# A change to a kernel

A Trainium2 kernel in raw Bass. Each change is traced through the code before it is run; then its result is given, and at the end why.

## The inputs

From the reference program:

~~~python
D_MODEL = 1024
BATCH = 1
SEQ = 512
DEPTH = 1
DEC_BATCH = 1
DEC_SEQ = 32
PAST_LEN = 256
CHUNK = 64
D_CONV = D_MODEL // 2
CONV_A_W = 3
D_SSD = D_MODEL // 2
SSD_HEAD_DIM = 64
SSD_HEADS = D_SSD // SSD_HEAD_DIM
SSD_GROUPS = 2
SSD_HPG = SSD_HEADS // SSD_GROUPS
SSD_STATE = 128
SSD_CONV_W = 4
XBC_DIM = D_SSD + 2 * SSD_GROUPS * SSD_STATE
IN_SIZES = (D_CONV, D_CONV, D_CONV, D_SSD, XBC_DIM, SSD_HEADS)
IN_DIM = sum(IN_SIZES)
D_MIX = D_CONV + D_SSD
N_MEM = 256
MEM_HEADS = 4
MEM_HEAD_DIM = D_MODEL // MEM_HEADS
D_ATT = MEM_HEADS * MEM_HEAD_DIM
PEER_HEADS = 8
N_KEYS = 128
N_EXPERTS = N_KEYS * N_KEYS
PEER_TOPK = 16
PEER_DK = 256
PEER_DK_HALF = PEER_DK // 2
PEER_BLOCK = 128
EPS = 1e-6
kernel_name = "hybrid_stream_conv_ssd_peer_step"
~~~

The reference program's inputs, by name, type and shape:

~~~text
x_prompt: float32 [1, 512, 1024]
x_sample: float32 [1, 32, 1024]
mem_prompt: float32 [1, 256, 1024]
cache_conv_a: float32 [1, 1, 2, 512]
cache_conv_ssd: float32 [1, 1, 3, 1024]
state_ssd: float32 [1, 1, 8, 64, 128]
cache_mem_k: float32 [1, 1, 256, 4, 256]
cache_mem_v: float32 [1, 1, 256, 4, 256]
ln_mix_w: float32 [1, 1024]
w_in: float32 [1, 1024, 3080]
conv_a_w: float32 [1, 3, 512]
conv_s_w: float32 [1, 4, 1024]
conv_s_b: float32 [1, 1024]
dt_bias: float32 [1, 8]
a_log: float32 [1, 8]
d_skip: float32 [1, 8]
ssd_norm_w: float32 [1, 512]
w_out: float32 [1, 1024, 1024]
ln_mem_w: float32 [1, 1024]
mem_norm_w: float32 [1, 1024]
w_mq: float32 [1, 1024, 1024]
w_mk: float32 [1, 1024, 1024]
w_mv: float32 [1, 1024, 1024]
w_mo: float32 [1, 1024, 1024]
ln_ffn_w: float32 [1, 1024]
w_pq: float32 [1, 1024, 2048]
sub_keys: float32 [1, 8, 2, 128, 128]
u_tab: float32 [1, 16384, 1024]
v_tab: float32 [1, 16384, 1024]
final_norm_w: float32 [1024]
~~~

## The kernel

This version passes the check below. Parts that the changes do not touch are left out, as marked.

~~~python
from contextlib import ExitStack
import numpy as np
import concourse.bass as bass
from concourse import mybir
ALU = mybir.AluOpType
ACT = mybir.ActivationFunctionType
AXX = mybir.AxisListType.X
F32 = mybir.dt.float32
U32 = mybir.dt.uint32
P = 128
D = 1024
DC = D // P
SEQ, SAM = 512, 32
NT = 5
NP = SEQ // P
DCONV, DSSD, XBC = 512, 512, 1024
HS, HP, NS = 8, 64, 128
NMEM, MH, MD = 256, 4, 256
PH, NK, TOPK = 8, 128, 16
NCO = 9 * TOPK
EPS = 1e-6
NEG = -3.0e38
NB = 8
BW = 256
NW = 3
RR = 4
GSTEPS = 2 * PH + 2
NBLK = NK
OH_TOK = 4
CH_TOK = 16
NCH = 2 * P // CH_TOK
GRP = 8
GRING = 2
KEPT = 5
NSP = NCH - KEPT
STAGED_IN = [c % 2 for c in range(NCH // 2)] + [2, 3, 4, 0, 1, 2, 3, 4]
SR = 3
HRING = 22
WRING = 4
SM_MIX, SM_MEMN, SM_LMEM, SM_SSD, SM_CA, SM_CS, SM_CB, SM_HA, SM_HS = 0, 8, 16, 24, 28, 40, 72, 80, 88
SM_COLS = 112
TG = [[0, 1], [2, 3, 4]]
# ... lines 43 to 48 stand in the diff
VEC_COLUMNS = ("dt_bias", "a_log", "d_skip")
def rows(t):
    return P if t < NP else SAM
def group(t):
    return int(t in TG[1])
def pos(t):
    return ORDER.index(t)
def soft_chain(tiles, between):
    order = [("s1", tiles[0]), ("s2", tiles[0])]
    for t, after in zip(tiles, tiles[1:] + [None]):
        order += [("s2b", t), ("s3", t)] + ([("s1", after), ("s2", after)] if after else []) + [("s4", t)]
    s = []
    for n, (part, t) in enumerate(order):
        s += [(part, t)]
        if part == "s3":
            s += [("s3b", t)]
        s += between.get((part, t), [])
# ... lines 66 to 96 stand in the diff
    s += [("q", g, m) for m in range(8)]
    mo = lambda q, t: [("mo", g, q, t)]
    if g == 0:
        s += [("a1", 0)] + kv[12:14] + [("a1", 1), ("a2p", 0)] + kv[14:16] + [("a2", 0), ("a2p", 1)] + mo(0, 0) + [("a2", 1)]
    else:
        s += [("a1", 2), ("a1", 3), ("a2p", 2), ("a2", 2), ("a1", 4), ("a2p", 3)] + mo(0, 2) + [("a2", 3)] + mo(1, 2)
        s += [("a2p", 4)] + mo(2, 2) + [("a2", 4)]
    s += [("mo", g, q, t) for q in range(4) for t in TG[g] if ("mo", g, q, t) not in s]
    s += [("norm", 2, t) for t in TG[g]] + [("turn", 2, t) for t in TG[g]]
    s += [("keep_x", DENSE[g])]
    if g == 0:
        s += [("norm", 0, t) for t in TG[1]]
    early = TG[1] if g else [0]
    for m in range(16):
        s += [("pq", g, m)]
        if m % 4 == 0 and m:
            s += [("sc", t, m // 4 - 1) for t in early]
    s += [("sc", t, 3) for t in early]
    if g == 0:
        s += [("sc", 1, b) for b in range(4)]
    return s
PE_US = {"const": 1.0, "turn": 1.3, "memn": 1.6, "in": 4.2, "q": 4.2, "pq": 4.2, "z": 3.8, "o": 3.8, "mo": 3.8, "kv": 3.8, "s1": 4, "s2": 6,
         "s3": 8, "s4": 3, "a1": 7, "a2p": 1.5, "a2": 4.5, "sc": 0.9, "dt": 3, "tt": 0.4, "gb": 1.2}
DVE_US = {"turn": 1.4, "memn": 2.4, "in": 0.3, "ca": 2.1, "cs": 2.2, "dt": 3.5, "s1": 2.6, "s2": 2.4, "s3": 4.8, "s4": 1.4, "o": 0.45, "mo": 0.45,
          "a1": 3.8, "norm": 1.2, "keep": 0.3, "rt": 1.9, "smd": 0.8, "tt": 0.6, "oh": 1.25, "d": 1.3, "v": 1.3, "final": 1.3}
EARLY_STEPS = 5
G0_SLOTS = 29
LONG = ("in", "z", "o", "q", "mo", "pq")
def dve_us(x):
    if x[0] == "turn" and x[1] == 2:
        return 0.0
    return DVE_US.get(x[0], 0.0)
def rt(t, pair):
    return [("rt", t, pair, k) for k in range(7)]
def soft(t):
    return [("sme", t), ("smd", t)]
# ... lines 133 to 142 left out
def batches(t):
    s = []
    for k in range(0, P // OH_TOK, 2):
        s += [("oh", t, k), ("oh", t, k + 1), ("gb", t, k), ("gb", t, k + 1)]
    return s
def plan():
    work = dense(0)
    lead = work.index(("sc", 0, 0)) + 1
# ... lines 151 to 159 left out
    step = lambda i: slots.index(("d", i, 0))
    one, early, mid, last = step(1), step(3), step(EARLY_STEPS), slots.index(("d", EARLY_STEPS + 1, G0_SLOTS - TOPK))
# ... lines 162 to 168 left out
    for w in work:
        if w[0] in LONG:
            out += held
            t_pe += sum(PE_US["gb"] for x in held if x[0] == "gb")
            held = []
        while (extra or late) and w[0] in LONG and t_dve < t_pe:
# ... lines 175 to 187 left out
            if x[0] in ("gb", "tt"):
# ... lines 189 to 205 left out
    for k in range(0, n, 2):
        g0 += [("oh", 2, k), ("oh", 2, k + 1)] + ahead[5 + k * 10 // n:5 + (k + 2) * 10 // n]
        g0 += [("gb", 2, k - 2), ("gb", 2, k - 1)] * (k > 0)
    g0 += [("gb", 2, n - 2), ("gb", 2, n - 1)]
    out += merged(g0, late_slots[4:-22]) + merged(ahead[15:], late_slots[-22:-10])
    one, two = slots.index(("d", PH + 1, 0)), slots.index(("d", PH + 3, 0))
# ... lines 212 to 236 left out
SMALL = [s for s in PLAN[PLAN.index(("lk", 0)):] if s[0] == "gb"]
def hot_places():
    at, last, turn = {}, {}, 0
    for seg in PLAN:
        if seg == ("a1", NP):
            free = PLAN.index(seg)
    for n, seg in enumerate(PLAN):
        if seg[0] == "oh":
            places = [0, 1] if n < free else [0, 1, 2] if seg[1] == DENSE[0] else [0, 1, 3, 4]
            place = places[turn % len(places)]
            at[seg[1:]] = (place, last.get(place))
            last[place] = ("gb",) + seg[1:]
            turn += 1
    return at
HOT = hot_places()
def jobs_of(seg):
    k = seg[0]
    if k == "turn":
        return [(("xt", seg[1], seg[2], q), "A" if seg[1] == 2 else "D") for q in range(2)]
    if k == "memn":
        return [(("mt", seg[1], q), "D") for q in range(2)]
# ... lines 258 to 260 left out
    if k in ("z", "kv", "q", "pq"):
# ... lines 262 to 264 left out
    if k == "gb" and seg not in SMALL:
# ... lines 266 to 268 left out
    if k == "s1":
        return [(("tx", seg[1]), "A"), (("tb", seg[1]), "A"), (("ac", seg[1]), "D"), (("cb", seg[1]), "D")]
    if k == "s2":
        return [(("ab", seg[1], 0), "A"), (("ab", seg[1], 1), "A")]
    if k == "s3":
        return [(("yo", seg[1]), "D"), (("yd", seg[1]), "D"), (("st", seg[1]), "D")]
    if k == "s4":
# ... lines 276 to 290 left out
ROOTS = [s for s in PLAN if s[0] in ("norm", "memn", "s4", "leave")]
# ... lines 292 to 297 left out
for _n, _s in enumerate(PLAN):
    _w = {"in": lambda g, b, m: ("w_in", {"gc": 512, "v": 1024, "gb": 0, "x0": 2048, "x1": 2560}[b] + BW * (m // 2), g),
          "z": lambda g, q, t: ("w_in", 1536 + BW * q, g), "kv": lambda k, q, m: (("w_mk", "w_mv")[k], BW * q, 0),
# ... lines 301 to 305 left out
BLOCK_AT = {b: i for i, b in enumerate((w, c, k[1] if k[0] != "kv" else 0) for w, c, k in BLOCKS)}
TOPK_LINKS = 40
def block_at(seg):
    return max([s[1] for s in PLAN[:PLAN.index(seg)] if s[0] == "vd"])
# ... lines 310 to 317 left out
def build_program(nc, a, o):
    ctx = ExitStack()
    with ctx:
        def sb(name, shape, dt=F32):
            return ctx.enter_context(nc.sbuf_tensor(name, shape, dt))
        def sem(name):
            return ctx.enter_context(nc.semaphore(name))
        X = sb("X", [P, NT, D])
# ... lines 326 to 339 left out
        EARLY = sb("EARLY", [P, 1024])
        M = sb("M", [P, 33224])
# ... lines 342 to 346 left out
            if len(shape) == 2:
                v = v.rearrange("p (a b) -> p a b", a=shape[0])
            if len(shape) == 3:
                v = v.rearrange("p (a b c) -> p a b c", a=shape[0], b=shape[1])
            return v
        tri = EARLY[:, 0:P]
        iota_i = EARLY[:, 3 * P:4 * P].bitcast(mybir.dt.int32)
        DTV = cut(EARLY, 512, 8, 3 * HS)
        SMT, WDT, OC = EARLY[:, 704:704 + SM_COLS], cut(EARLY, 816, DC, HS), EARLY[:, 880:944]
        TABLES = EARLY[:, 704:704 + SM_COLS + DT_COLUMNS]
        E3, EX, HX, HU = EARLY[:, 944:968], EARLY[:, 968:992], cut(EARLY, 992, 8, 3), cut(EARLY, 1016, 4, 2)
        RING, SCO, ARO = 6144, 14336, 18432
        def ar(off, *shape):
            return cut(M, ARO + off, *shape)
        WB = cut(M, 0, NW, DC, BW)
        UBLK = cut(M, 0, SR, DC, P)
        VBLK = cut(M, SR * D, SR, D)
        UA, VA = cut(M, RING, RR, D), cut(M, RING + RR * D, RR, D)
        SCA = cut(M, SCO, 2, 2 * PH * NK)
        STG = [cut(M, SCO + r * P * CH_TOK, P, CH_TOK) for r in range(KEPT)]
        LAST = cut(M, SCO, KEPT, P, CH_TOK)
        ACC = XN[:, 0, :]
        HR = ar(6144, HRING, 2 * P)
        GR = [ar(11776 + k * NSP * GRP * CH_TOK, NSP, GRP, CH_TOK) for k in range(GRING)]
        WR = HST[:, :, :].rearrange("p a b -> p (a b)").rearrange("p (r n) -> p r n", r=WRING)
        LU, LG, LX = [2 + 256, 2 + 256 + 2 + SAM], [256, 256 + 2 + SAM], [3 + 256, 3 + 256 + 3 + SAM]
        U = ar(0, 4, LU[1])
        GB = ar(1168, 4, LG[1])
        XB = ar(2328, 8, LX[1])
        YBT = ar(4680, 4, NG[1])
        ZS = ar(5832, 3, 512)
        XTK = ar(7368, HS, HP)
        CT = ar(7368, 2, LX[1])
        XDT = ar(7880, HS, HP)
        XDD = ar(8392, HS, HP)
        BT = ar(8904, 256)
# ... lines 383 to 388 stand in the diff
        V0 = cut(M, RING, 2, D)
        MEM = V0
        JUNK = cut(M, RING + 2048, D)
        MT = cut(M, RING + 4096, DC, NMEM)
        KT0 = cut(M, SCO, DC, NMEM)
        PR = ar(12488, MH, NMEM)
        PT = ar(13512, 8, P)
        QTg = [ar(0, DC, n) for n in NG]
        VV = ar(4096, 2, 2, D)
        KTB = ar(8192, 2, DC, NMEM)
        QPg = [ar(0, 16, n) for n in NG]
        SKT = ar(4608, 16, P)
        SCB = ar(6656, 4, 512)
        SCN = ar(8704, 4, 512)
        g_ = [0]
        def take_(*shape, u=False):
            n = int(np.prod(shape))
            v = PT_[:, g_[0]:g_[0] + n]
            g_[0] += n
            if u:
                v = v.bitcast(U32)
            if len(shape) == 2:
                v = v.rearrange("p (a b) -> p a b", a=shape[0])
            if len(shape) == 3:
                v = v.rearrange("p (a b c) -> p a b c", a=shape[0], b=shape[1])
            return v
        TS2 = take_(2, P)
        TV0, TV1, TI = take_(3 * 8), take_(TOPK), take_(2, 2, TOPK, u=True)
        TOPS = [[TV0[:, 0:8], TV0[:, 16:24]], [TV1[:, 0:8], TV1[:, 8:16]]]
        COF = take_(NCO)
        CO2 = take_(NCO)
        CPA = take_(2, 2, TOPK, u=True)
        take_(1024 - 2 * NCO - 4 * TOPK)
        EQF = cut(PT_, g_[0] - 1024, 1024).bitcast(U32)
        CP = CPA[:, 0]
        CA, KEY = [cut(PT_, 4 * TOPK * k, 4, TOPK).bitcast(U32) for k in range(2)]
        TAGF = take_(2, TOPK)
        TAG = TAGF.bitcast(U32)
        EQS = cut(PT_, 8 * TOPK, 2, 2 * TOPK).bitcast(U32)
        SCS = take_(2, 256)
        I12 = take_(2, 2, P)
        GATE = take_(4, PH, TOPK)
        GATES = take_(2, TOPK)
        GS = take_(2, PH)
        TT = take_(2, 3, P)
        LOW = TT[:, 1, 0, :].rearrange("p (h k) -> p h k", h=PH)
        OHF = take_(2 * OH_TOK * 2 * P)
        OH = [cut(OHF, k * OH_TOK * 2 * P, OH_TOK, 2, P) for k in range(2)] + [ar(off, OH_TOK, 2, P) for off in (10752, 12488, 13512)]
        HID, GH, WT = take_(2, TOPK), take_(2, TOPK), take_(2, TOPK)
        assert g_[0] <= 5960, g_[0]
        x_in = [sem(f"x_in{t}") for t in range(NT)]
        small_in, vec_in, mem_in, state_in = map(sem, "small_in vec_in mem_in state_in".split())
        kb_in, vv_in, sk_in, gain_in = map(sem, "kb_in vv_in sk_in gain_in".split())
        w_in = [sem(f"w_in{i}") for i in range(NW)]
        const_step, const_ok = sem("const_step"), sem("const_ok")
        pe_done = sem("pe_done")
        ev = {"A": sem("act_drained"), "D": sem("dve_drained")}
        act_step, dve_step = sem("act_step"), sem("dve_step")
# ... lines 447 to 453 stand in the diff
            sem, "da_done dec_done ex_done le_done m_done xdt_done xdd_done hst_done y_done".split())
        ya_done, mx_done, p_done = map(sem, "ya_done mx_done p_done".split())
        topk_step, topk_done, lg_done, exps_done, gates_step, gates_done = map(
            sem, "topk_step topk_done lg_done exps_done gates_step gates_done".split())
        relaid_x, relaid_s = sem("relaid_x"), sem("relaid_s")
        ua_in, va_in = [sem(f"ua_in{r}") for r in range(RR)], [sem(f"va_in{r}") for r in range(RR)]
        u_used, v_added, gelu_done, w_done = map(sem, "u_used v_added gelu_done w_done".split())
        ublk_in, vblk_in = [sem(f"ublk_in{r}") for r in range(SR)], [sem(f"vblk_in{r}") for r in range(SR)]
        lk_done, h_done, wr_done, vd_done = map(sem, "lk_done h_done wr_done vd_done".split())
        xd_done, oh_done, oh_used, g_out, closed = map(sem, "xd_done oh_done oh_used g_out closed".split())
        hot_done, tt_done, tt_out, fold_done = map(sem, "hot_done tt_done tt_out fold_done".split())
        gs_out, gr_in = [sem(f"gs_out{r}") for r in range(KEPT)], [sem(f"gr_in{r}") for r in range(GRING)]
        y_norm, y_out, first_closed = sem("y_norm"), sem("y_out"), sem("first_closed")
        def loc(t, gap=0):
            s0 = TG[group(t)].index(t) * P
            return slice(s0 + (gap if t == NP else 0), s0 + (gap if t == NP else 0) + rows(t))
        def segs(g, hist):
            first = (slice(0, 256), slice(hist, hist + 256))
            if g == 0:
                return [first]
            s0 = 256 + {0: 2, 2: 4, 3: 6}[hist]
            return [first, (slice(256, 256 + SAM), slice(s0, s0 + SAM))]
        def wait_job(eng, key):
            eng.wait_ge(pe_done, SEQN[key] + 1)
        def wait_drained(eng, key):
            eng.wait_ge(ev[OWNER[key]], ORD[key] + 1)
        def bank_of(key):
            return PSB[:, SEQN[key] % NB, :]
        def bc(ap, shape):
            return ap.broadcast_to(shape)
        def ring_in(eng, arrived, i, s):
            eng.wait_ge(arrived[s % RR], 16 * (i * (TOPK // RR) + s // RR + 1))
        def softs_before(t):
            return SOFTS.index(t)
        def hot_buffer(t, n):
            return OH[HOT[t, n][0]]
        def wait_routed(eng, t):
            eng.wait_ge(topk_done, routed_up_to(t))
        def score_at(t, b):
# ... lines 493 to 498 left out
            return [GAIN[:, 0:512], GAIN[:, 512:1024], EARLY[:, 0:512], EARLY[:, 512:1024]][b]
# ... lines 500 to 505 left out
        def _(sp):
# ... lines 507 to 514 left out
            for i in range(NW, len(BLOCKS)):
# ... lines 516 to 521 left out
                if i == BLOCK_AT[("w_mq", 2 * BW, 0)]:
                    wait_drained(sp, ("kv", 0, 3, 1))
                    sp.dma_start(o["mk_t"], KT0).then_inc(outs, 16)
                if i == BLOCK_AT[("w_pq", BW, 0)]:
                    wait_drained(sp, ("kv", 1, 3, 1))
                    sp.dma_start(o["mv"].rearrange("l b (t p) h d -> p (l b t) (h d)", p=P), V0).then_inc(outs, 16)
                if i == BLOCK_AT[("w_mq", 2 * BW, 1)]:
                    sp.wait_ge(oc_done, 1)
# ... lines 530 to 564 left out
            def leave(t):
                sp.wait_ge(y_norm, FINALS.index(t) + 1)
                dst = yp[t] if t < NP else o["y_sample"].rearrange("b p d -> (b p) d")
                sp.dma_start(dst, X[0:rows(t), t, :]).then_inc(y_out, 16)
            sp.wait_ge(xs_done, SCALED.index(("norm", 2, NP)) + 1)
# ... lines 570 to 610 left out
            def link(ins):
                n[0] += 1
                ins.then_inc(const_step, 1)
                pool.wait_ge(const_step, n[0])
# ... lines 615 to 662 left out
        def _(pe):
            def open_job(key):
                n = SEQN[key]
                if n >= NB:
                    wait_drained(pe, JOBS[n - NB][0])
                return bank_of(key)
            def done(ins):
                ins.then_inc(pe_done, 1)
            def use_block(name, col, g):
                i = BLOCK_AT[(name, col, g)]
                pe.wait_ge(w_in[i % NW], 16 * (i // NW + 1))
                return WB[:, i % NW]
            def transposes(key, parts, n=P):
                b = open_job(key)
                for c, src in enumerate(parts):
                    k = src.shape[0]
                    last = pe.transpose(b[0:n, c * P:c * P + k], src, ident[0:k, 0:k])
                done(last)
            def feature_major(key, w, half, src, n):
                b = open_job(key)
                for c in range(DC):
                    last = pe.matmul(b[:, 0:n], w[:, c, half * P:(half + 1) * P], src[:, c, :], start=(c == 0), stop=(c == DC - 1))
                done(last)
            def token_major(key, w, n, lhs):
                b = open_job(key)
                for c in range(DC):
                    last = pe.matmul(b[0:n, 0:BW], lhs(c), w[:, c, :], start=(c == 0), stop=(c == DC - 1))
                done(last)
            def turn(ph, t):
                pe.wait_ge(xs_done, SCALED.index(("norm", ph, t)) + 1)
                for q in range(2):
                    transposes(("xt", ph, t, q), [XN[0:rows(t), t, (4 * q + c) * P:(4 * q + c + 1) * P] for c in range(4)])
            def const():
                pe.wait_ge(const_ok, 1)
            def memn(t):
                pe.wait_ge(xs_done, SCALED.index(("memn", t)) + 1)
# ... lines 699 to 705 stand in the diff
                feature_major(("in", g, b, m), w, m % 2, XTg[g], NG[g])
            def dt(g):
                b = open_job(("dt", g))
                pe.wait_ge(small_in, 16)
                for i, t in enumerate(TG[g]):
                    for c in range(DC):
                        last = pe.matmul(b[0:rows(t), i * HS:(i + 1) * HS], XTg[g][:, c, loc(t)], WDT[:, c, :],
                                         start=(c == 0), stop=(c == DC - 1))
                done(last)
            def z(g, q, t):
                token_major(("z", g, q, t), use_block("w_in", 1536 + BW * q, g), rows(t), lambda c: XTg[g][:, c, loc(t)])
            def kv(k, q, j):
                if k == 0:
                    feature_major(("kv", 0, q, j), use_block("w_mk", BW * q, 0), j, MT, NMEM)
                else:
                    token_major(("kv", 1, q, j), use_block("w_mv", BW * q, 0), P, lambda c: MT[:, c, j * P:(j + 1) * P])
            def s1(t):
                if t == TG[group(t)][0]:
                    pe.wait_ge(silu_done, 8 * (group(t) + 1))
                    pe.wait_ge(dta_done, group(t) + 1)
                n, g = rows(t), group(t)
                cs, lt = loc(t, 3), TG[g].index(t)
                b = open_job(("tx", t))
                for c in range(4):
                    last = pe.transpose(b[0:n, c * P:(c + 1) * P], XB[:, c, cs], ident[:, :])
                done(last)
                b = open_job(("tb", t))
                for k in range(2):
                    last = pe.transpose(b[0:n, k * P:(k + 1) * P], XB[:, 4 + k, cs], ident[:, :])
                done(last)
                b = open_job(("ac", t))
                done(pe.matmul(b[0:n, 0:HS], tri[0:n, 0:n], DTV[0:n, 7, lt * HS:(lt + 1) * HS], start=True, stop=True))
                b = open_job(("cb", t))
                for k in range(2):
                    last = pe.matmul(b[0:n, k * P:k * P + n], XB[:, 4 + k, cs], XB[:, 6 + k, cs], start=True, stop=True)
                done(last)
            def s2(t):
# ... lines 743 to 749 left out
            def s3(t):
                n, st, cs = rows(t), int(t == NP), loc(t, 3)
# ... lines 752 to 758 left out
                for k in range(2):
                    last = pe.matmul(b[0:n, k * 256:(k + 1) * 256], XB[:, 6 + k, cs], HST[:, st, k * 256:(k + 1) * 256],
# ... lines 761 to 775 left out
            def s4(t):
                pe.wait_ge(xs_done, SCALED.index(("s4", t)) + 1)
                transposes(("yt", t), [Y[0:rows(t), 2 * c:2 * c + 2, :] for c in range(4)])
            def o_(g, q, t):
                if q == 0:
                    wait_drained(pe, ("yt", t))
                    pe.wait_ge(ya_done, 4 * (g + 1))
                token_major(("o", g, q, t), use_block("w_out", BW * q, g), rows(t),
                            lambda c: GB[:, c, loc(t, 2)] if c < 4 else YBT[:, c - 4, loc(t)])
            def q_(g, m):
                if m == 0:
                    wait_drained(pe, ("xt", 1, TG[g][-1], 1))
                feature_major(("q", g, m), use_block("w_mq", BW * (m // 2), g), m % 2, XTg[g], NG[g])
            def a1(t):
                g, n, st = group(t), rows(t), int(t == NP)
                if t == TG[g][0]:
                    wait_drained(pe, ("q", g, 7))
                    if g == 0:
                        wait_drained(pe, ("kv", 0, 3, 1))
# ... lines 795 to 810 left out
            def a2(t):
# ... lines 812 to 814 left out
                if g == 0:
                    wait_drained(pe, ("kv", 1, 3, 1))
# ... lines 817 to 830 left out
            def pq(g, m):
                if m == 0:
                    wait_drained(pe, ("xt", 2, TG[g][-1], 1))
# ... lines 834 to 869 left out
            def gb(t, n):
                m = DENSE.index(t) * P // OH_TOK + n
                if ("gb", t, n) not in SMALL:
                    bank = open_job(("gb", t, n))
# ... lines 874 to 881 left out
                if ("gb", t, n) not in SMALL:
# ... lines 883 to 911 left out
            does = {"const": const, "turn": turn, "memn": memn, "in": in_, "dt": dt, "z": z, "kv": kv,
                    "s1": s1, "s2": s2, "s3": s3, "s4": s4, "o": o_, "q": q_, "a1": a1, "a2p": a2p, "a2": a2, "mo": mo,
                    "pq": pq, "sc": sc, "lk": lk, "tt": tt, "gb": gb, "vd": vd, "fold": fold}
# ... lines 915 to 918 left out
        def _(act):
# ... lines 920 to 925 left out
            def link(ins):
                nstep[0] += 1
                ins.then_inc(act_step, 1)
                act.wait_ge(act_step, nstep[0])
            def root_mean_square(key, junk, x, n, width):
                col = ROOTS.index(key)
                link(act.activation(junk, x, ACT.Square, scale=width ** -0.5, accum_out=SS[0:n, col:col + 1]))
                act.activation(SS[0:n, col:col + 1], SS[0:n, col:col + 1], ACT.Sqrt, bias=EPSC[0:n, :]).then_inc(root_done, 1)
            def norm(ph, t):
                n, g = rows(t), group(t)
                if (ph, t) == (0, 1):
                    act.wait_ge(sq_done, 1)
                    col = ROOTS.index(("norm", 0, 1))
                    act.activation(SS[:, col:col + 1], SS[:, col:col + 1], ACT.Sqrt, bias=EPSC[:, :], scale=1.0 / D).then_inc(root_done, 1)
                    return
                if ph == 0:
                    act.wait_ge(x_in[t], 16)
                else:
                    wait_drained(act, (("o", "mo")[ph - 1], g, 3, t))
                root_mean_square(("norm", ph, t), XN[0:n, t, :], X[0:n, t, :], n, D)
            def turn(ph, t):
                n, g = rows(t), group(t)
                if ph == 2:
                    for q in range(2):
                        b = begin(("xt", 2, t, q)).rearrange("p (c m) -> p c m", c=4)
                        drained(act.copy(XTg[g][:, 4 * q:4 * q + 4, loc(t)], b[:, :, 0:n]))
            def memn(t):
                act.wait_ge(mem_in, 16)
                root_mean_square(("memn", t), JUNK, MEM[:, t, :], P, D)
            def in_(g, b, m):
                if OWNER[("in", g, b, m)] == "D":
                    return
                dst, base, hist = {"gc": (U, 0, 2), "gb": (GB, 0, 0), "x0": (XB, 0, 3), "x1": (XB, 4, 3)}[b]
                ps = begin(("in", g, b, m))
                for s_, d_ in segs(g, hist):
                    last = act.copy(dst[:, base + m, d_], ps[:, s_])
                drained(last)
            def dt(g):
                w = HS * len(TG[g])
                act.wait_ge(sp_nx, g + 1)
                act.activation(DTV[:, 2, 0:w], DTV[:, 1, 0:w], ACT.Exp).then_inc(sp_e, 1)
                if g == 0:
                    act.wait_ge(vec_in, 16)
                    act.activation(EA[:, :], VB[:, HS:2 * HS], ACT.Exp).then_inc(ea_done, 1)
# ... lines 970 to 976 stand in the diff
                act.activation(CT[:, c % 2, 0:LX[1] - 3], XB[:, c, 0:LX[1] - 3], ACT.Copy,
                               scale=SMT[:, SM_CS + c:SM_CS + c + 1]).then_inc(tap_done, 1)
            def cs(g, c):
                ln = LX[g] - 3
                if g == 1:
                    for k in ([0, 1] if c == 0 else [c + 1] if c < 7 else []):
                        tap(k)
                act.wait_ge(conv_done, 8 * g + c + 1)
                act.activation(XB[:, c, 0:ln], CT[:, c % 2, 0:ln], ACT.Silu, bias=SMT[:, SM_CB + c:SM_CB + c + 1]).then_inc(silu_done, 1)
            def z(g, q, t):
                b = begin(("z", g, q, t))
                drained(act.activation(ZS[0:rows(t), TG[g].index(t), q * BW:(q + 1) * BW], b[0:rows(t), 0:BW], ACT.Silu))
            def kv(k, q, j):
                b = begin(("kv", k, q, j))
                drained(act.copy(KT0[:, 2 * q + j, :] if k == 0 else V0[:, j, q * BW:(q + 1) * BW], b[:, 0:BW]))
            def s1(t):
                n, lt = rows(t), TG[group(t)].index(t)
                act.wait_ge(dta_done, group(t) + 1)
                act.copy(DA[0:n], bc(DTV[0:n, 7, lt * HS:(lt + 1) * HS].unsqueeze(2), [n, HS, P])).then_inc(da_done, 1)
                if pos(t):
                    act.wait_ge(y_done, pos(t))
                b = begin(("tx", t))
                drained(act.copy(XTK[0:n], b[0:n, :].rearrange("p (h q) -> p h q", h=HS)))
                b = begin(("tb", t))
                drained(act.copy(BT[0:n, :], b[0:n, 0:256]))
            def s2(t):
                n = rows(t)
                wait_drained(act, ("ac", t))
                for k in range(2):
                    b = begin(("ab", t, k)).rearrange("p (h l) -> p h l", h=4)
                    act.copy(E3[:, HS + 4 * k:HS + 4 * k + 4], b[:, :, n - 1])
                    for h in range(4):
                        hh = 4 * k + h
                        last = act.activation(LE[0:n, hh, 0:n], b[0:n, h, 0:n], ACT.Relu, bias=E3[0:n, hh:hh + 1], scale=-1.0)
                    drained(last)
                act.wait_ge(ev["A"], ORD[("ab", t, 1)] + 1)
# ... lines 1013 to 1015 left out
            def s4(t):
                n = rows(t)
                act.wait_ge(y_done, pos(t) + 1)
                root_mean_square(("s4", t), T1[0:n], Y[0:n], n, DSSD)
            def q_(g, m):
                drained(act.copy(QTg[g][:, m, :], begin(("q", g, m))[:, 0:NG[g]]))
            def keep_x(t):
                g = group(t)
                for u in TG[g]:
                    wait_drained(act, ("xt", 2, u, 1))
                act.copy(XN[:, t, :].rearrange("p (c n) -> p c n", c=DC), XTg[g][:, :, loc(t)]).then_inc(xd_done, 1)
            def a1(t):
                n, o4 = rows(t), (pos(t) % 2) * MH
                if t != TG[group(t)][0]:
# ... lines 1030 to 1051 left out
            def sc(t, b4):
                if (t, b4) == (3, 0):
                    act.wait_ge(xs_done, SCALED.index(("norm", 2, NP)) + 1)
# ... lines 1055 to 1080 left out
            def oh(t, n):
                d = DENSE.index(t)
# ... lines 1083 to 1088 left out
            def gb(t, n):
                tok = DENSE.index(t) * P + OH_TOK * n
# ... lines 1091 to 1094 left out
                if at == 0 and c >= 2:
                    if r >= 2 and STAGED_IN.index(r) == c:
# ... lines 1097 to 1099 left out
                small = ("gb", t, n) in SMALL
                if small:
                    k = SMALL.index(("gb", t, n))
                    act.wait_ge(oh_used, k + 1)
                    bank = PSB[:, 6 + k % 2, :]
                else:
                    bank = begin(("gb", t, n))
# ... lines 1107 to 1111 left out
                if at + OH_TOK == CH_TOK and c < NSP:
                    if small:
                        act.wait_ge(g_out, k + 1)
                    else:
                        act.wait_ge(ev["A"], ORD[("gb", t, n)] + 1)
                    act.dma_start(spill[:, :, c, :].rearrange("k p x -> p k x"),
                                  STG[r].rearrange("p (k i) x -> p k (i x)", i=GRP)).then_inc(gs_out[r], 16)
            def leave(t):
                n = rows(t)
                if t in CLOSED:
                    act.wait_ge(closed, CLOSED.index(t) + 1)
# ... lines 1123 to 1129 left out
            does = {"norm": norm, "turn": turn, "memn": memn, "in": in_, "dt": dt, "cs": cs, "z": z, "kv": kv, "s1": s1, "s2": s2, "s4": s4,
                    "q": q_, "a1": a1, "a2p": a2p, "a2": a2, "pq": pq, "sc": sc,
                    "keep_x": keep_x, "sme": soft_exp, "ge": gelu, "lk": lk, "oh": oh, "gb": gb, "leave": leave}
# ... lines 1133 to 1136 left out
        def _(dve):
# ... lines 1138 to 1143 left out
            def link(ins):
                nstep[0] += 1
                ins.then_inc(dve_step, 1)
                dve.wait_ge(dve_step, nstep[0])
            def inv_rms(key, n):
                col = ROOTS.index(key)
                dve.wait_ge(root_done, col + 1)
                link(dve.reciprocal(RS[0:n, col:col + 1], SS[0:n, col:col + 1]))
                return RS[0:n, col:col + 1]
            def scaled_drain(key, dst, col, n):
                b = begin(key).rearrange("p (c m) -> p c m", c=4)[:, :, 0:n]
                drained(dve.tensor_tensor(dst, b, bc(SMT[:, col:col + 4].unsqueeze(2), [P, 4, n]), ALU.mult))
            def const():
                dve.wait_ge(small_in, 16)
            def state():
                dve.memset(HST[:, 0, :], 0.0).then_inc(hst_done, 1)
            def sq(t):
                col = ROOTS.index(("norm", 0, t))
                dve.wait_ge(const_ok, 1)
                dve.wait_ge(x_in[t], 16)
                dve.tensor_tensor_reduce(XN[:, t, :], X[:, t, :], X[:, t, :], 1.0, 0.0, ALU.mult, ALU.add, SS[:, col:col + 1]).then_inc(sq_done, 1)
            def norm(ph, t):
                n, g = rows(t), group(t)
                rs = inv_rms(("norm", ph, t), n)
                if ph == 2:
                    dve.wait_ge(gain_in, 16)
                    dve.scalar_tensor_tensor(out=XN[0:n, t, :], in0=X[0:n, t, :], scalar=rs, in1=GAIN[0:n, :],
                                             op0=ALU.mult, op1=ALU.mult).then_inc(xs_done, 1)
                    return
                dve.tensor_scalar(XN[0:n, t, :], X[0:n, t, :], rs, None, ALU.mult).then_inc(xs_done, 1)
            def turn(ph, t):
                n, g = rows(t), group(t)
                if (ph, t) == (0, TG[1][0]):
                    dve.wait_ge(xd_done, 1)
                for q in range(2 * (ph < 2)):
                    scaled_drain(("xt", ph, t, q), XTg[g][:, 4 * q:4 * q + 4, loc(t)], (SM_MIX, SM_LMEM)[ph] + 4 * q, n)
            def memn(t):
                rs = inv_rms(("memn", t), P)
                dve.tensor_scalar(MEM[:, t, :], MEM[:, t, :], rs, None, ALU.mult).then_inc(xs_done, 1)
# ... lines 1183 to 1189 stand in the diff
                        wait_job(dve, ("sc", 1, 3))
                    dve.tensor_copy(U[:, :, 0:2], HU[:, :, :])
                    last = dve.tensor_copy(XB[:, :, 0:3], HX[:, :, :])
                    if g == 1:
# ... lines 1194 to 1200 stand in the diff
                    wait_drained(dve, ("in", g, "gc", m))
                    ps = begin(("in", g, b, m))
                    for s_, d_ in segs(g, 2):
                        last = dve.tensor_tensor(U[:, m, d_], ps[:, s_], U[:, m, d_], ALU.mult)
                    drained(last)
                    return
                ps = begin(("in", g, b, m))
                for s_, d_ in segs(g, 3):
                    last = dve.tensor_copy(XB[:, {"x0": 0, "x1": 4}[b] + m, d_], ps[:, s_])
                drained(last)
            def wait_block(g, b):
                for m in (2, 3):
                    wait_drained(dve, ("in", g, b, m))
            def keep(g, b):
                wait_block(g, {"u": "v"}.get(b, b))
                nk, c0, nc_, src, hist = (2, 0, 4, U, HU) if b == "u" else (3, {"x0": 0, "x1": 4}[b], 4, XB, HX)
                s1_ = slice(c0, c0 + nc_)
                if g == 0:
                    dve.tensor_copy(hist[:, s1_, :], src[:, s1_, 256:256 + nk]).then_inc(kept, 1)
                    return
                width = 4 if b == "u" else 8
# ... lines 1222 to 1228 stand in the diff
            def ca(g, c):
                if c == 0:
# ... lines 1231 to 1237 stand in the diff
                dve.tensor_tensor(GB[:, c, 0:ln], GB[:, c, 0:ln], acc, ALU.mult).then_inc(ya_done, 1)
                dve.wait_ge(ya_done, 4 * g + c + 1)
            def cs(g, c):
                ln = LX[g] - 3
                w = lambda k: SMT[:, SM_CS + 8 * k + c:SM_CS + 8 * k + c + 1]
# ... lines 1243 to 1250 stand in the diff
                if g == 1:
                    dve.wait_ge(tap_done, c + 1)
                else:
                    link(dve.tensor_scalar(acc, XB[:, c, 0:ln], w(0), None, ALU.mult))
                for k in (1, 2):
                    link(dve.scalar_tensor_tensor(out=acc, in0=XB[:, c, k:k + ln], scalar=w(k), in1=acc, op0=ALU.mult, op1=ALU.add))
                dve.scalar_tensor_tensor(out=acc, in0=XB[:, c, 3:3 + ln], scalar=w(3), in1=acc, op0=ALU.mult, op1=ALU.add).then_inc(conv_done, 1)
            def dt(g):
                w, nt = HS * len(TG[g]), len(TG[g])
                r = lambda k: DTV[:, k, 0:w]
                b = begin(("dt", g))
                dve.wait_ge(vec_in, 16)
                dve.wait_ge(const_ok, 2)
                if g == 1:
                    dve.tensor_tensor(DTV[0:SAM, 0, 2 * HS:3 * HS], b[0:SAM, 2 * HS:3 * HS], VB[0:SAM, 0:HS], ALU.add)
                drained(dve.tensor_tensor(DTV[:, 0, 0:2 * HS].rearrange("p (t h) -> p t h", h=HS),
                                          b[:, 0:2 * HS].rearrange("p (t h) -> p t h", h=HS),
                                          bc(VB[:, 0:HS].unsqueeze(1), [P, 2, HS]), ALU.add))
                dve.wait_ge(ev["D"], ORD[("dt", g)] + 1)
                dve.scalar_tensor_tensor(out=r(1), in0=r(0), scalar=-1.0, in1=r(0), op0=ALU.mult, op1=ALU.min).then_inc(sp_nx, 1)
                dve.wait_ge(sp_e, g + 1)
                dve.tensor_scalar(r(3), r(2), 1.0, None, ALU.add).then_inc(sp_u, 1)
                dve.wait_ge(sp_u, g + 1)
                link(dve.tensor_scalar(r(5), r(3), -1.0, None, ALU.add))
                link(dve.scalar_tensor_tensor(out=r(7), in0=r(5), scalar=0.0, in1=r(2), op0=ALU.is_equal, op1=ALU.mult))
                dve.wait_ge(sp_l, g + 1)
                link(dve.scalar_tensor_tensor(out=r(4), in0=r(5), scalar=0.0, in1=r(4), op0=ALU.not_equal, op1=ALU.mult))
                link(dve.tensor_scalar(r(5), r(5), 2.0 ** -24, None, ALU.max))
                link(dve.reciprocal(r(5), r(5)))
                link(dve.tensor_tensor(r(4), r(4), r(2), ALU.mult))
                link(dve.tensor_tensor(r(4), r(4), r(5), ALU.mult))
                link(dve.tensor_tensor(r(4), r(4), r(7), ALU.add))
                link(dve.scalar_tensor_tensor(out=r(6), in0=r(0), scalar=0.0, in1=r(4), op0=ALU.max, op1=ALU.add))
                dve.wait_ge(ea_done, 1)
                v3 = lambda k: r(k).rearrange("p (t h) -> p t h", h=HS)
                dve.scalar_tensor_tensor(out=v3(7), in0=v3(6), scalar=-1.0, in1=bc(EA[:, :].unsqueeze(1), [P, nt, HS]),
                                         op0=ALU.mult, op1=ALU.mult).then_inc(dta_done, 1)
                dve.wait_ge(dta_done, g + 1)
            def s1(t):
                n, g = rows(t), group(t)
                lt = TG[g].index(t)
# ... lines 1292 to 1298 left out
            def s2(t):
# ... lines 1300 to 1303 left out
            def s2b(t):
# ... lines 1305 to 1313 left out
            def s3(t):
                n, g, st = rows(t), group(t), int(t == NP)
                lt = TG[g].index(t)
# ... lines 1317 to 1320 left out
            def s3b(t):
                n, g, st = rows(t), group(t), int(t == NP)
                lt = TG[g].index(t)
# ... lines 1324 to 1332 left out
                dve.tensor_tensor(Y[0:n], Y[0:n], ZS[0:n, lt, :].rearrange("p (h q) -> p h q", h=HS), ALU.mult).then_inc(y_done, 1)
            def s4(t):
                n = rows(t)
                rs = inv_rms(("s4", t), n)
                dve.wait_ge(y_done, pos(t) + 1)
# ... lines 1338 to 1456 left out
            def add(i, s):
# ... lines 1458 to 1465 left out
                acc = ACC if t == NP else X[:, t, :]
                if n:
                    dve.wait_ge(v_added, n)
                dve.scalar_tensor_tensor(out=acc, in0=row, scalar=w, in1=acc, op0=ALU.mult, op1=ALU.add).then_inc(v_added, 1)
# ... lines 1470 to 1490 left out
            def oh(t, n):
                d = DENSE.index(t)
# ... lines 1493 to 1503 left out
                if before in SMALL:
                    dve.wait_ge(oh_used, SMALL.index(before) + 1)
# ... lines 1506 to 1541 left out
            does = {"sq": sq, "const": const, "state": state, "norm": norm, "turn": turn, "memn": memn, "in": in_, "keep": keep, "ca": ca, "cs": cs, "dt": dt,
                    "s1": s1, "s2": s2, "s3": s3, "s4": s4, "o": residual("o"), "a1": a1, "mo": residual("mo"),
                    "rt": route, "smd": soft_sum, "d": dot, "v": weighted, "s2b": s2b, "s3b": s3b, "tt": tt, "fold": fold, "oh": oh, "w": w, "close": close,
# ... lines 1545 to 1565 left out
def _taken_apart(r, np):
    tails = np.asarray(r["out_tails"])
    rows = lambda first, k, c: tails[:, first:first + k * c].reshape(P, k, c).transpose(1, 2, 0).reshape(1, 1, k, c * P)
    state = lambda x: np.asarray(x).reshape(NS, HS, HP).transpose(1, 2, 0).reshape(1, 1, HS, HP, NS)
    mk = np.asarray(r["out_mk_t"]).transpose(2, 1, 0).reshape(1, 1, NMEM, MH, MD)
    return (r["out_y_prompt"], r["out_y_sample"], rows(0, 2, 4), rows(16, 3, 8), state(r["out_st_p_t"]), mk, r["out_mv"],
            rows(8, 2, 4), rows(40, 3, 8), state(r["out_st_s_t"]))
# ... lines 1573 to 1589 left out
~~~

## The check

Each version is built for the chip and then run in the instruction-level simulator with its race detector on. The run must end, and the outputs must be finite and agree with the reference within bounds. A version can fail by a data race, a semaphore race, a deadlock, NaN or inf, wrong values, a read of memory that it has not written, or a refusal by the build. The simulator fills memory that was never written with NaN and refuses most reads of bytes that still belong to an earlier tile. The race detector takes semaphore waits and drains, with what follows from them, as order. Queue order serves between TensorE's matmuls and transposes, except in the row-tile case below; on another engine it does not order a compute instruction's write after an earlier compute instruction's read, whatever the distance. It also counts as data races, when nothing orders them, two engines on one PSUM bank and 32-partition quadrant, reads included; two matmuls from different row tiles of one tiling mode into one bank and quadrant; and two Pool instructions in which different Q7 cores both read or both write the same 16 partitions, the cores being counted from each operand's start partition. A wait on an engine's compute instruction covers its earlier compute instructions. Most reads of SBUF or PSUM bytes last written under another tensor's name are refused, padding included.

## Change 1, to the kernel above

~~~diff
--- before.py
+++ after.py
@@ -43,6 +43,7 @@
 ORDER = TG[0] + TG[1]
 NG = [2 * P, 2 * P + SAM]
 DENSE = [1, 2]
+FIRST_IN = ["gc", "x0"]
 CLOSED = [4, 1, 2]
 SMALL_COLUMNS = ("ln_mix_w", "mem_norm_w", "ln_mem_w", "ssd_norm_w", "conv_a_w", "conv_s_w", "conv_s_b", "cache_conv_a", "cache_conv_ssd")
 DT_COLUMNS = DC * HS
@@ -66,31 +67,34 @@
     return s
 def dense(g):
     s = []
+    kv = [("kv", kv, q, mt) for kv in range(2) for q in range(4) for mt in range(2)] * (g == 0)
     if g == 0:
         s += [("sq", 1), ("norm", 0, 0), ("const",), ("norm", 0, 1), ("turn", 0, 0), ("turn", 0, 1)]
-    else:
-        s += [("turn", 0, t) for t in TG[1]]
-    for b in ("gc", "v", "gb", "x0"):
-        s += [("in", g, b, m) for m in range(4)]
-        if g == 0 and b in ("gc", "v"):
-            s += [("state",)] * (b == "gc") + [("memn", "gc v".split().index(b))]
-    s += [("keep", g, "u"), ("keep", g, "x0")]
-    s += [("ca", g, 0), ("ca", g, 1), ("in", g, "x1", 0), ("ca", g, 2), ("in", g, "x1", 1), ("ca", g, 3), ("cs", g, 0),
-          ("in", g, "x1", 2), ("cs", g, 1), ("in", g, "x1", 3), ("dt", g), ("keep", g, "x1"), ("cs", g, 2)]
-    z = [("z", g, q, t) for t in TG[g] for q in range(2)]
-    kv = [("kv", kv, q, mt) for kv in range(2) for q in range(4) for mt in range(2)] * (g == 0)
-    for c in range(3, 8):
-        n = int(g == 0 or c < 6)
-        s += z[:n] + [("cs", g, c)]
-        z = z[n:]
-    if g == 0:
-        s += z
+        for b in ("gc", "v", "gb", "x0"):
+            s += [("in", g, b, m) for m in range(4)]
+            if b in ("gc", "v"):
+                s += [("state",)] * (b == "gc") + [("memn", "gc v".split().index(b))]
+        s += [("keep", g, "u"), ("keep", g, "x0")]
+        s += [("ca", g, 0), ("ca", g, 1), ("in", g, "x1", 0), ("ca", g, 2), ("in", g, "x1", 1), ("ca", g, 3), ("cs", g, 0),
+              ("in", g, "x1", 2), ("cs", g, 1), ("in", g, "x1", 3), ("dt", g), ("keep", g, "x1"), ("cs", g, 2)]
+        z = [("z", g, q, t) for t in TG[g] for q in range(2)]
+        for c in range(3, 8):
+            s += z[:1] + [("cs", g, c)]
+            z = z[1:]
         s += soft_chain(TG[0], {("s1", 0): kv[0:1], ("s2", 0): kv[1:3], ("s2", 1): kv[3:5], ("s4", 0): kv[5:7],
                                 ("s3", 1): kv[7:9], ("s4", 1): kv[9:10]})
     else:
+        i = lambda b, *ms: [("in", g, b, m) for m in ms]
+        z = [("z", g, q, t) for q in range(2) for t in TG[g]]
+        cs = lambda *cc: [("cs", g, c) for c in cc]
+        s += [("turn", 0, t) for t in TG[1]] + i("x0", 0, 1, 2, 3) + [("keep", g, "x0")] + i("x1", 0) + cs(0) + i("x1", 1) + cs(1)
+        s += i("x1", 2) + cs(2) + i("x1", 3) + [("dt", g), ("keep", g, "x1")] + cs(3) + z[0:1] + cs(4) + z[1:2] + cs(5) + z[2:3] + cs(6)
+        s += z[3:4] + cs(7) + i("gc", 0, 1, 2)
+        vca = lambda m: i("v", m) + [("ca", g, m)]
         o = {t: [("o", 1, q, t) for q in range(3)] for t in TG[1][:2]}
-        s += soft_chain(TG[1], {("s1", 2): z[0:1], ("s2", 2): z[1:2], ("s2", 3): z[2:3], ("s4", 2): o[2][0:1], ("s2", 4): o[2][1:3],
-                                ("s4", 3): o[3][0:1], ("s3", 4): o[3][1:3]})
+        s += soft_chain(TG[1], {("s1", 2): z[4:5], ("s2", 2): z[5:6] + i("gc", 3), ("s2", 3): i("gb", 0, 1, 2),
+                                ("s2b", 3): i("gb", 3), ("s2", 4): vca(0) + vca(1) + vca(2),
+                                ("s2b", 4): vca(3) + [("keep", g, "u")], ("s3", 4): o[2][0:2] + o[3][0:2]})
     s += [("o", g, q, t) for q in range(4) for t in TG[g] if ("o", g, q, t) not in s]
     s += [("norm", 1, t) for t in TG[g]] + kv[10:12]
     s += [("turn", 1, t) for t in TG[g]]
@@ -383,6 +387,7 @@
         CBM = ar(9160, 2, P)
         Y = ar(9416, HS, HP)
         T1 = ar(9928, HS, HP)
+        TAPS = EARLY[:, P:P + LG[1]]
         DA = ar(10440, HS, P)
         LE = ar(11464, HS, P)
         XTg = [ar(12488, DC, n) for n in NG]
@@ -447,7 +452,7 @@
         root_done, sq_done = sem("root_done"), sem("sq_done")
         xs_done = sem("xs_done")
         tap_done = sem("tap_done")
-        conv_done, silu_done, kept = sem("conv_done"), sem("silu_done"), sem("kept")
+        hist_done, conv_done, silu_done, kept = sem("hist_done"), sem("conv_done"), sem("silu_done"), sem("kept")
         oc_done, outs = sem("oc_done"), sem("outs")
         sp_nx, sp_e, sp_u, sp_l, ea_done, dta_done = map(sem, "sp_nx sp_e sp_u sp_l ea_done dta_done".split())
         da_done, dec_done, ex_done, le_done, m_done, xdt_done, xdd_done, hst_done, y_done = map(
@@ -699,7 +704,7 @@
                 for q in range(2):
                     transposes(("mt", t, q), [MEM[:, t, (4 * q + c) * P:(4 * q + c + 1) * P] for c in range(4)])
             def in_(g, b, m):
-                if b == "gc" and m == 0:
+                if (b, m) == (FIRST_IN[g], 0):
                     wait_drained(pe, ("xt", 0, TG[g][-1], 1))
                 col = {"gc": 512, "v": 1024, "gb": 0, "x0": 2048, "x1": 2560}[b]
                 w = use_block("w_in", col + BW * (m // 2), g)
@@ -970,7 +975,8 @@
                 act.wait_ge(sp_u, g + 1)
                 act.activation(DTV[:, 4, 0:w], DTV[:, 3, 0:w], ACT.Ln).then_inc(sp_l, 1)
             def tap(c):
-                act.wait_ge(ya_done, 4 + 3 + c % 2)
+                act.wait_ge(y_done, len(TG[0]))
+                act.wait_ge(hist_done, 2)
                 wait_drained(act, ("in", 1, "x0" if c < 4 else "x1", c % 4))
                 if c >= 2:
                     act.wait_ge(silu_done, 8 + c - 1)
@@ -1183,7 +1189,7 @@
                 for q in range(2):
                     scaled_drain(("mt", t, q), MT[:, 4 * q:4 * q + 4, t * P:(t + 1) * P], SM_MEMN + 4 * q, P)
             def in_(g, b, m):
-                if b == "gc" and m == 0:
+                if (b, m) == (FIRST_IN[g], 0):
                     dve.wait_ge(const_ok, 2)
                     if g == 1:
                         dve.wait_ge(kept, 3)
@@ -1194,7 +1200,8 @@
                         dve.tensor_copy(U[:, :, 258:260], SMT[:, SM_HA:SM_HA + 8].rearrange("p (k c) -> p c k", k=2))
                         dve.tensor_copy(XB[:, :, 259:262], SMT[:, SM_HS:SM_HS + 24].rearrange("p (k c) -> p c k", k=3))
                         last = dve.memset(GB[:, :, 256:258], 0.0)
-                    link(last)
+                    last.then_inc(hist_done, 1)
+                    dve.wait_ge(hist_done, g + 1)
                 if OWNER[("in", g, b, m)] == "A":
                     return
                 if b == "v":
@@ -1222,7 +1229,7 @@
                 for j, first in ((0 if b == "u" else 16, 256), (8 if b == "u" else 40, 256 + SAM + nk)):
                     dst = OC[:, j:j + nk * width].rearrange("p (k c) -> p c k", k=nk)[:, s1_, :]
                     last = dve.tensor_copy(dst, src[:, s1_, first:first + nk])
-                if b == "x1":
+                if b == "u":
                     last.then_inc(oc_done, 1)
                 else:
                     link(last)
@@ -1231,7 +1238,7 @@
                     wait_block(g, "gb")
                 ln = LG[g]
                 w = lambda k: SMT[:, SM_CA + 4 * k + c:SM_CA + 4 * k + c + 1]
-                acc = CT[:, c % 2, 0:ln]
+                acc = TAPS[:, 0:ln]
                 link(dve.tensor_scalar(acc, U[:, c, 0:ln], w(0), None, ALU.mult))
                 for k in (1, 2):
                     link(dve.scalar_tensor_tensor(out=acc, in0=U[:, c, k:k + ln], scalar=w(k), in1=acc, op0=ALU.mult, op1=ALU.add))
@@ -1243,8 +1250,6 @@
                 if c >= 2:
                     dve.wait_ge(silu_done, 8 * g + c - 1)
                 wait_drained(dve, ("in", g, "x0" if c < 4 else "x1", c % 4))
-                if c == 4 and g == 1:
-                    dve.wait_ge(oc_done, 1)
                 if c in (0, 4) and g == 0:
                     dve.wait_ge(kept, 2 if c == 0 else 3)
                 acc = CT[:, c % 2, 0:ln]
~~~

### Trace

1. Hunks in order.
   - `FIRST_IN = ["gc", "x0"]`: names each group's first input block.
   - `dense`: group 0 keeps its order. Group 1 becomes x0, x1, cs, z, gc, then gc 3, gb, v and ca inside the soft chain. This alters PLAN, the bank sequence and the block sequence.
   - `TAPS = EARLY[:, P:P + LG[1]]`: a new buffer in EARLY.
   - `hist_done`: a new semaphore.
   - PE `in_`: the first-block wait follows FIRST_IN.
   - ACT `tap`: the `ya_done` wait becomes `y_done` and `hist_done`.
   - DVE `in_`: the history is written at the first block and increments `hist_done`.
   - `keep`: `oc_done` moves from x1 to u.
   - `ca`: the accumulator moves from CT to TAPS.
   - DVE `cs`: the `oc_done` wait is removed.

2. TAPS extent. LG[1] = 256+2+32 = 290, so TAPS is EARLY columns 128..418. `tri` is 0..128, `iota_i` is 384..512 and DTV starts at 512. Columns 384..418 overlap `iota_i`. Does ca destroy a live iota? DVE passes `dve.wait_ge(const_ok, 2)` at ("in",0,"gc",0), before ca(0,0). The Pool lines that read iota are left out. No printed use follows const_ok 2, so no fault is shown. tri is not touched and still serves `ac` in group 1.

3. EARLY is later a score buffer (`EARLY[:, 0:512]`). The wait `(t, b4) == (3, 0)` on norm 2 of tile 4 fits that buffer. That norm runs on DVE after every ca(1,·), and its `xs_done` covers the earlier DVE instructions. The choice of tile in score_at is left out. Tile 1 cannot use columns 0..128, since tri is read afterwards.

4. One accumulator instead of two: can ca(c+1) overwrite TAPS while the GB product of ca(c) still reads it? The product increments `ya_done` and the next line is `dve.wait_ge(ya_done, 4 * g + c + 1)`. The values are 1..4 in group 0 and 5..8 in group 1. The three taps before it use `link`. This also meets the Trainium skill's warning (VectorE) that the per-op DRAIN does not secure a same-engine read after write. Both operands are fp32 in SBUF. Closed.

5. `hist_done`: DVE increments it at ("in",0,"gc",0) to 1 and at ("in",1,"x0",0) to 2, waiting for `g + 1` each time. In group 1 `last` is the GB memset and the copies stand before it, so the wait covers them. ACT waits for 2, which only the second increment can meet. The group-1 histories wait for `kept` 3, which the three group-0 keeps provide. No semaphore race.

6. CT against XTK and XDT. CT is ar 7368..7956, XTK 7368..7880, XDT 7880..8392. Tap 0 now writes before ca(1) exists. Are the group-0 readers done? `act.wait_ge(y_done, len(TG[0]))` waits for 2, the final product of tile 1 in s3b. XTK reuse in ACT s1 relies on this same semaphore. XDD and BT lie outside CT. The printed readers are ordered.

7. CT against SCB (6656..8704), which also overlaps. Group-0 scores may sit there, read by DVE `rt`. Tap's `hist_done` 2 covers every DVE instruction before ("in",1,"x0",0). Any rt that plan() places after that point and before the taps would be unordered. Previously ca was the first CT writer, sixteen input jobs into the group; now the window opens after four. The placement loop and score_at are left out, so this stays an open exposure and not a shown fault. The earlier z of tile 4 (ZS 6856..7112) has the same exposure.

8. Tap order. cs(1,0) runs taps 0 and 1; both x0 jobs precede it. cs(1,1) runs tap 2, which waits silu_done 9, given by cs(1,0). cs(1,3) runs tap 4, needing x1 0, already issued. cs(1,6) runs tap 7. DVE cs(c) waits `tap_done` c+1, given at cs(c-1). All waits point backward in the plan.

9. Keep before the in-place Silu. Silu writes XB 0..291, including columns 256..259 that keep reads. keep x0 stands before cs(0). keep x1 stands before cs(3), and channels 4..7 come later. Both copies end in `link(last)`, so the later `conv_done` that ACT waits for implies they have finished. The removed `oc_done` wait is therefore covered; leaving it would have waited on keep u, which is later in the plan.

10. `oc_done` now comes from keep u, the last of the three on DVE. It covers x0 and x1. SP waits for it at block w_mq 2*BW of group 1. The v blocks and w_out blocks precede that block, and keep u stands before the o jobs, so SP has already issued everything keep u needs.

11. Weight ring, NW = 3. z q1 and gc 1 are live together while z[4] and z[5] finish. The next block, gb 0, takes z q1's slot after z[5]. Then gb 0, gb 1, v 0, v 1, o 0, o 1 follow. For o, q0 and q1 alternate over tiles 2 and 3, two live blocks, and q2 enters after q1 of tile 4. The ring suffices; BLOCKS is derived from PLAN.

12. o against ca and yt. PE `o_` at q 0 waits `ya_done` 8 and the tile's yt. The chain order is s2 4, v0..v2 with ca0..ca2, s4 3, s2b 4, v3 with ca3, keep u, s3 4, s3b 4, o of tiles 2 and 3. Both yt jobs and ca(1,3) precede. ca's wait for gb 2 and 3 is met because gb 3 stands after s2b 3. v m needs gc m; gc 3 is in s2 2.

13. Banks, eight of them. Around tile 4: tx n, tb n+1, ac n+2, cb n+3, ab n+4 and n+5, v0..v2 n+6..n+8, yt n+9, v3 n+10. v2 waits for tx, yt for tb, v3 for ac. tx and tb drain in ACT s1. ac must drain before ACT s2 proceeds, which waits for it. Even if cb drained only in s2b it would be soon enough, absent inserted jobs. No cycle appears.

14. Aliases of the delayed data. XTg[1] (12488..14792) stays live through v3. LE ends at 12488, so the chain does not touch it. It is rewritten after xt 1 jobs, later on PE than v3. U and GB (0..2328) are disjoint from the chain's buffers. QTg[1] overwrites them after xt 1 is drained by DVE, past ca and keep u. PE `s1` still waits silu_done 16 before tx, so XTK follows the last CT read.

15. Weighing. Every printed dependency moved by the reordering has a wait. The riskiest new access is ACT's early write of CT in tap; `y_done` 2 and `hist_done` 2 order it after the printed readers. The remaining exposure is a race with unseen rt placement over SCB, the only ranked fault and merely possible. The forecast is a pass, with a data race as the chief alternative.

Verdict before the run: it passes the check (chance of passing: 68 in 100).

### Result

The version failed with a data race.

~~~text
RaceCondition: Single-core race (core 0)
READ(M) without proper synchronization with prior op WRITE(M) which is DVE instruction #579, but this READ is only synchronized with DVE instructions through #577.
Prior Instruction I-10624 : DVE TensorTensor wait:S[pe_done]>=192 out=[dt.float32@M_set+18434:[[33224, 128], [1, 256]]] in=[dt.float32@PSB_set+3584:[[4096, 128], [1, 256]], dt.float32@M_set+18434:[[33224, 128], [1, 256]]] op=AluOpType.mult 
Current Instruction I-10628 : DVE TensorScalarPtr wait:S[act_drained]>=118 out=[dt.float32@EARLY_set+128:[[1024, 128], [1, 290]]] in=[dt.float32@M_set+18432:[[33224, 128], [1, 290]], dt.float32@EARLY_set+732:[[1024, 128], [1, 1]]] op0=AluOpType.mult reverse0=False op1=AluOpType.bypass reverse1=False apply_transpose=False is_tensor_scalar_addr=False is_scalar_tensor_tensor=False is_tensor_tensor_scan=False negate_second_output=False  update:S[dve_step]++1
~~~

## Trying a fix

The prior write is DVE #579, the TensorTensor into M+18434, 256 columns: the first segment of v job 0 in group 1, since U starts at ARO 18432 plus two history columns. The current read, M+18432 over 290 columns into EARLY+128, is the first tap of `ca(1, 0)`; it is ordered only through #577. Its act_drained wait covers gb, not U. Formerly `("keep", g, "u")` stood before every ca, and its `wait_block` on v supplied the order. The new `vca` line puts each ca straight after its v, with keep u last. Channels 1 to 3 have the same slip. The repair needs a wait for v job c's drain in each ca; moving keep u forward would need all four v jobs first and undo the interleaving.

~~~diff
--- before.py
+++ after.py
@@ -1239,4 +1239,5 @@
                 ln = LG[g]
                 w = lambda k: SMT[:, SM_CA + 4 * k + c:SM_CA + 4 * k + c + 1]
+                wait_drained(dve, ("in", g, "v", c))
                 acc = TAPS[:, 0:ln]
                 link(dve.tensor_scalar(acc, U[:, c, 0:ln], w(0), None, ALU.mult))
~~~

The v job's drain sits on its last segment, and a wait on it covers the first one too, so all 292 columns of U are ordered before the taps of every channel. Each v stands before its ca on the same engine, so no deadlock arises; in group 0 the wait is already met. The risk left is a second fault hidden later in the new group-1 order, such as buffer reuse in left-out lines. That weighs less than the clear cure. Chance of passing: 82 in 100.

The patched version passed the check.

The run confirms that with a wait on v job c in each ca the check passes; it is no proof for a chip, where the patched version was not run. The patch cures the fault: it orders each product before its taps and gives up neither the interleaving nor any other part of the change. In group 0 the wait is already met through keep u. No run tested channels 1 to 3 apart from channel 0.

## Why change 1 failed

The rule is that a DVE read of what an earlier DVE instruction wrote needs a drain, or a wait on a count which that write, or a later one on DVE, raises, be it direct or through another engine that made that wait; place in the queue is not enough. It comes from the check's terms. Before the change, the `wait_block` in keep u gave that order for all four products.

The Trainium skill (VectorE) says DRAIN does not make a same-engine read after write safe. Its measured cases are a statistic read as a scalar and a tail of a tile, not this long read from column 0, so harm on a chip is unclear.

The trace in hindsight. Step 12 failed. It listed "v0..v2 with ca0..ca2", then closed with "ca's wait for gb 2 and 3 is met" and "v m needs gc m". It treated the product's place before `ca` on the DVE queue as enough and did not ask which wait tells `ca` that `U[:, c]` has landed.

Step 4 cited the very warning about the per-op DRAIN, yet applied it only to TAPS and the GB product, not to `ca`'s other input.

The printed code showed it: `drained(last)` after the v product, `if c == 0` before the only opening wait in `ca`, and `wait_block(g, {"u": "v"}.get(b, b))` in a keep that now stands after v 3. ca(1,1) to ca(1,3) have no opening wait at all in the failing version. Step 15's claim that every moved dependency has a wait is therefore false.

The exposure over SCB in step 7 was not what the detector reported; the patch does not touch it, and the patched version passed. Its count is one short, which changes nothing here: in plan order `cs(0)` stands behind five input jobs, the four x0 jobs and x1 0.

To carry over. When a reordering moves a DVE consumer ahead of a step that waited on DVE's own drain counter, look for another wait on each of the consumer's inputs, since a wait on ACT's counter does not cover a DVE write just before it, unless ACT waited for that write, directly or through another engine.
